# A change to a kernel

A Trainium2 kernel in Tile. Each change is traced through the code before it is run; then its result is given, and at the end why.

## The inputs

From the reference program:

~~~python
D_MODEL = 1024
BATCH = 1
SEQ = 2048
DEPTH = 1
DEC_BATCH = 8
DEC_SEQ = 8
PAST_LEN = 2048
PAGE_SIZE = 128
HEAD_DIM = 64
MIX_WIDTH = D_MODEL
A_W = MIX_WIDTH // 2
B_W = MIX_WIDTH - A_W
H_ATTN = A_W // HEAD_DIM
H_RWKV = B_W // HEAD_DIM
BRANCHES = ((128, 1), (512, 4), (2048, 16))
MAX_WINDOW = 2048
MAX_DIL = 16
Q_BLOCK = 128
NUM_BUCKETS = 32
MAX_DISTANCE = 2048
LORA_W = 64
LORA_A = 64
LORA_G = 160
N_SHIFT = 3 * B_W + LORA_W + LORA_A + LORA_G
N_IN = 3 * A_W + N_SHIFT
D_FF = 4 * D_MODEL
RMS_EPS = 1e-6
GN_EPS = 64e-5
NEG_INF = -1e30
kernel_name = 'hybrid_dilated_attn_rwkv7_step'
f32 = jnp.float32
_drawn_inputs = setup_inputs
def setup_inputs(seed: int = 0) -> dict:
    key = jax.random.key(seed)
    ks = jax.random.split(key, 32)
    L = DEPTH
    lw = min(MAX_WINDOW, PAST_LEN)
    nrm = lambda kk, shape, s: jax.random.normal(kk, shape, f32) * s
    return {
        'x_prompt': nrm(ks[0], (BATCH, SEQ, D_MODEL), 1.0),
        'x_sample': nrm(ks[1], (DEC_BATCH, DEC_SEQ, D_MODEL), 1.0),
        'cache_k_win': nrm(ks[2], (L, DEC_BATCH, lw, H_ATTN, HEAD_DIM), 1.0),
        'cache_v_win': nrm(ks[3], (L, DEC_BATCH, lw, H_ATTN, HEAD_DIM), 1.0),
        'state_wkv': nrm(ks[4], (L, DEC_BATCH, H_RWKV, HEAD_DIM, HEAD_DIM), 0.3),
        'state_shift': nrm(ks[5], (L, DEC_BATCH, N_SHIFT), 1.0),
        'bias_table': nrm(ks[6], (NUM_BUCKETS, H_ATTN), 0.5),
        'ln1_g': 1.0 + nrm(ks[7], (L, D_MODEL), 0.02),
        'w_in': nrm(ks[8], (L, D_MODEL, N_IN), D_MODEL ** -0.5),
        'q_norm_g': 1.0 + nrm(ks[9], (L, HEAD_DIM), 0.02),
        'k_norm_g': 1.0 + nrm(ks[10], (L, HEAD_DIM), 0.02),
        'mu_shift': jax.random.uniform(ks[11], (L, N_SHIFT), f32),
        'w0': jax.random.uniform(ks[12], (L, B_W), f32, -6.0, 1.0),
        'w_lora2': nrm(ks[13], (L, LORA_W, B_W), 0.1),
        'a0': nrm(ks[14], (L, B_W), 0.5),
        'a_lora2': nrm(ks[15], (L, LORA_A, B_W), 0.1),
        'g_lora2': nrm(ks[16], (L, LORA_G, B_W), LORA_G ** -0.5),
        'k_k': 0.85 + nrm(ks[17], (L, B_W), 0.05),
        'k_a': 1.0 + nrm(ks[18], (L, B_W), 0.05),
        'r_k': nrm(ks[19], (L, H_RWKV, HEAD_DIM), 0.1),
        'lnx_g': 1.0 + nrm(ks[20], (L, B_W), 0.02),
        'lnx_b': nrm(ks[21], (L, B_W), 0.02),
        'w_out': nrm(ks[22], (L, D_MODEL, D_MODEL), D_MODEL ** -0.5),
        'ln2_g': 1.0 + nrm(ks[23], (L, D_MODEL), 0.02),
        'w_mlp1': nrm(ks[24], (L, D_MODEL, D_FF), D_MODEL ** -0.5),
        'w_mlp2': nrm(ks[25], (L, D_FF, D_MODEL), D_FF ** -0.5),
    }
def setup_inputs(seed=0):
    import zlib
    import numpy as np
    out = dict(_drawn_inputs(seed))
    spreads = {}
    factors = {'q_norm_g': 154.715,
     'lnx_g': 21.77,
     'lnx_b': 23.059,
     'ln2_g': 9.632,
     'bias_table': 7.164,
     'r_k': 5.125}
    for name, (base, spread) in spreads.items():
        noise = np.random.default_rng([zlib.crc32(name.encode()), seed]).standard_normal(out[name].shape)
        drawn = base * np.exp(spread * noise) if base else spread * noise
        out[name] = __import__('jax').numpy.asarray(drawn.astype(out[name].dtype))
    for name, factor in factors.items():
        out[name] = (out[name] * factor).astype(out[name].dtype)
    return out
~~~

## The kernel

This version passes the check below. Parts that the changes do not touch are left out, as marked.

~~~python
from contextlib import ExitStack
import math
import numpy as np
import concourse.bass as bass
import concourse.tile as tile
from concourse import mybir
F32 = mybir.dt.float32
F32R = mybir.dt.float32r
AF = mybir.ActivationFunctionType
ALU = mybir.AluOpType
AX = mybir.AxisListType
PSUM = bass.MemoryType.PSUM
DRAM = bass.MemoryType.DRAM
P = 128
D = 1024
KT = D // P
T = 2048
NS = 64
NG = 4
GT = 512
UT = 256
C = 32
DECAY = math.exp(-0.5)
NEG = -1e30
def bc(ap, axis, n):
    a = ap.unsqueeze(axis)
    shape = list(a.shape)
    shape[axis] = n
    return a.broadcast_to(shape)
def host_inputs(inp):
# ... lines 31 to 47 left out
    def fm(a, n):
        z = np.zeros(n * P, np.float32)
        z[:a.size] = np.asarray(a).ravel()
        return f(z.reshape(n, P).T)
# ... lines 52 to 55 left out
    out["qkg"] = f(np.stack([np.tile(inp["q_norm_g"][0], 2), np.tile(inp["k_norm_g"][0], 2)], 1))
    out["lw"] = f(inp["w_lora2"][0])
    out["la"] = f(inp["a_lora2"][0])
    out["lg"] = f(inp["g_lora2"][0])
    ss = np.zeros((15 * P, 8), np.float32)
    ss[:1824] = inp["state_shift"][0].T
    out["shift0"] = f(ss.reshape(15, P, 8).transpose(1, 0, 2))
    s0 = inp["state_wkv"][0].transpose(3, 0, 1, 2).reshape(64, 8, 4, 2, 64)
    out["wkv0"] = f(s0.transpose(3, 0, 1, 2, 4).reshape(P, 8, 4, 64))
    out["ident"] = np.eye(P, dtype=np.float32)
    ii = np.arange(P)
    out["blk1"] = f((ii[:, None] // 64) == (ii[None, :] // 64))
    out["sel2"] = f((ii[:, None] // 64) == np.arange(2)[None, :])
    s = np.arange(64)[:, None] % 32
    t = np.arange(64)[None, :]
    m = np.where(t < 32, s < t, s <= t - 32)
    out["cmask"] = f(np.concatenate([m, m], 0))
    out["eye2"] = f(np.concatenate([np.eye(64), np.eye(64)], 0))
    tab = np.concatenate([np.asarray(inp["bias_table"]), np.ones((1, 8))], 0)
    out["btab"] = f(tab)
    out["oneh"] = _onehot()
    sl = np.zeros((16, 4, P), np.float32)
    for ty in range(2):
# ... lines 79 to 83 left out
    for g in range(4):
        for ty in range(2):
            for c in range(4):
                d2[:, g, ty, 4 * ty + c] = pp[:, 0] // 8 == 4 * g + c
    out["mcon"] = f(np.concatenate([pp // 32 == np.arange(4), pp % 32 == np.arange(32), pp % 8 == np.arange(8), d2.reshape(P, 256)], 1))
    out["wsel"] = sl
    kc, vc = inp["cache_k_win"][0], inp["cache_v_win"][0]
# ... lines 91 to 99 left out
def _bucket(dist):
    dist = np.maximum(dist, 0)
    large = 16 + (np.log(np.maximum(dist, 1) / 16) / math.log(2048 / 16) * 16).astype(np.int32)
    return np.where(dist < 16, dist, np.minimum(large, 31)).astype(np.int32)
BRANCH = ((128, 1), (512, 4), (2048, 16))
def _onehot():
    z = np.zeros((33, 3, 384), np.float32)
    for b, (w, d) in enumerate(BRANCH):
        for x in range(384):
            j = 255 - x
            if 0 <= j <= 128:
                z[_bucket(np.array(j * d)), b, x] = 1
            else:
                z[32, b, x] = NEG
    return z
def _sample_onehot():
    z = np.zeros((33, 3 * 528 + 1544), np.float32)
    def put(col, dist, d):
        j = dist // d
        if dist % d == 0 and 0 <= j <= 128:
            z[_bucket(np.array(dist)), col] = 1
        else:
            z[32, col] = NEG
# ... lines 123 to 128 left out
OUTS = {
# ... lines 130 to 138 left out
def build(tc, I, O, dbg=None, upto=9):
    nc = tc.nc
    ctx = ExitStack()
    with ctx:
        _build(ctx, tc, nc, I, O, dbg or {}, upto)
def _build(ctx, tc, nc, I, O, dbg, upto):
    V, S, PE, G = nc.vector, nc.scalar, nc.tensor, nc.gpsimd
    def stt(out, in0, scalar, in1, op0, op1):
        V.scalar_tensor_tensor(out=out, in0=in0, scalar=scalar, in1=in1, op0=op0, op1=op1)
    def tsc(out, in0, s1, s2, op0, op1):
        V.tensor_scalar(out, in0, s1, s2, op0, op1)
    def tt(out, a, b, op):
        V.tensor_tensor(out, a, b, op)
    def act(out, in_, func, bias=0.0, scale=1.0, **kw):
        S.activation(out, in_, func, bias=bias, scale=scale, **kw)
    def pool(**kw):
        if kw.get("space") is not DRAM:
            kw["reuse_waits"] = "tile"
        return tc.tile_pool(**kw)
    const = ctx.enter_context(pool(name="const", bufs=1))
    dram = ctx.enter_context(pool(name="dram", bufs=1, space=DRAM))
    dat = ctx.enter_context(pool(name="dat", bufs=2, space=DRAM))
    ident = const.tile([P, P], F32, name="ident")
    nc.sync.dma_start(out=ident, in_=I["ident"])
    ones = const.tile([P, P], F32, name="ones")
    G.memset(ones, 1.0)
    mhalf = const.tile([P, 32], F32, name="mhalf")
    G.memset(mhalf, -0.5)
    ph1 = ExitStack()
    c1 = ph1.enter_context(pool(name="c1", bufs=1))
    def cload(name, shape=None, eng=nc.sync):
        t = c1.tile(list(I[name].shape) if shape is None else shape, F32, name="c_" + name)
        eng.dma_start(out=t, in_=I[name])
        return t
    blk1 = cload("blk1")
    ln1 = cload("ln1")
    mu = cload("mu")
    pv = const.tile(list(I["pv"].shape), F32, name="c_pv")
    nc.sync.dma_start(out=pv, in_=I["pv"])
    qkg = cload("qkg")
    sel2 = cload("sel2")
    cmask = cload("cmask")
    rmask = c1.tile([P, 256], mybir.dt.bfloat16, name="rmask")
    G.memset(rmask, 1.0)
    G.memset(rmask[:, 0:256:C], 0.0)
    mu1 = c1.tile([P, 15], F32, name="mu1")
    tsc(mu1, mu, -1.0, 1.0, ALU.mult, ALU.add)
    w0h = c1.tile([P, 4], F32, name="w0h")
    tsc(w0h, pv[:, 0, :], 0.5, None, ALU.mult, ALU.bypass)
    a0h = c1.tile([P, 4], F32, name="a0h")
    tsc(a0h, pv[:, 1, :], 0.5, None, ALU.mult, ALU.bypass)
    hkk = c1.tile([P, 4], F32, name="hkk")
    tsc(hkk, pv[:, 2, :], 0.5, None, ALU.mult, ALU.bypass)
    nkk = c1.tile([P, 4], F32, name="nkk")
    tsc(nkk, pv[:, 2, :], -1.0, None, ALU.mult, ALU.bypass)
    hka = c1.tile([P, 4], F32, name="hka")
    tsc(hka, pv[:, 3, :], 0.5, None, ALU.mult, ALU.bypass)
    oka = c1.tile([P, 4], F32, name="oka")
    tsc(oka, pv[:, 3, :], -0.5, 1.0, ALU.mult, ALU.add)
    kkv, rkv_, lxg, lxb = pv[:, 2, :], pv[:, 4, :], pv[:, 5, :], pv[:, 6, :]
    gq = c1.tile([P, 1], F32, name="gq")
    tsc(gq, qkg[:, 0:1], 0.125, None, ALU.mult, ALU.bypass)
    gk = qkg[:, 1:2]
    shift0 = cload("shift0")
    sho = c1.tile([P, 15, 9], F32, name="sho")
    V.memset(sho, 0.0)
    carry = sho[:, :, 8]
    lws = c1.tile([P, 512], F32R, name="lws")
    las = c1.tile([P, 512], F32R, name="las")
    lwl = c1.tile([P, 512], F32R, name="lwl")
    lgh = c1.tile([P, 512], F32R, name="lgh")
    lgl = c1.tile([P, 512], F32R, name="lgl")
    lgt = c1.tile([96, 512], F32R, name="lgt")
    with pool(name="lt", bufs=1) as lt:
        a = lt.tile([P, 512], F32, name="lwa")
        nc.sync.dma_start(out=a[0:64], in_=I["lw"])
        nc.sync.dma_start(out=a[64:128], in_=I["la"])
        act(lws[0:64], a[0:64], AF.Copy)
        act(lws[64:128], a[0:64], AF.Copy)
        act(las[64:128], a[64:128], AF.Copy)
        act(las[0:64], a[64:128], AF.Copy)
        tt(lwl[0:64], a[0:64], lws[0:64].bitcast(F32), ALU.subtract)
        tt(lwl[64:128], a[64:128], las[64:128].bitcast(F32), ALU.subtract)
        b = lt.tile([P, 512], F32, name="lgb")
        nc.sync.dma_start(out=b, in_=I["lg"][0:128])
        act(lgh, b, AF.Copy)
        tt(lgl, b, lgh.bitcast(F32), ALU.subtract)
        b2 = lt.tile([32, 512], F32, name="lgb2")
        nc.sync.dma_start(out=b2, in_=I["lg"][128:160])
        act(lgt[0:32], b2, AF.Copy)
        act(lgt[32:64], b2, AF.Copy)
        tt(lgt[64:96], b2, lgt[0:32].bitcast(F32), ALU.subtract)
    qhD = dram.tile([4, P, T], F32, name="qhD")
    qlD = dram.tile([4, P, T], F32, name="qlD")
    khD = dram.tile([4, P, T], F32, name="khD")
    klD = dram.tile([4, P, T], F32, name="klD")
    vD = dram.tile([T, 512], F32, name="vD")
    vSD = dram.tile([NS, 512], F32, name="vSD")
    qSD = dram.tile([4, P, NS], F32, name="qSD")
    kSD = dram.tile([4, P, NS], F32, name="kSD")
    xsD = dram.tile([15, P, T + NS], F32, name="xsD")
    mixA = dram.tile([4, P, T + NS], F32, name="mixA")
    mixR = dram.tile([4, P, T + NS], F32, name="mixR")
    rw = ph1.enter_context(pool(name="rw", bufs=1))
    rw2 = ph1.enter_context(pool(name="rw2", bufs=2))
    rw3 = ph1.enter_context(pool(name="rw3", bufs=2))
    drw = ph1.enter_context(pool(name="drw", bufs=2, space=DRAM))
    pms = ph1.enter_context(pool(name="pms", bufs=2, space=PSUM))
    pch = ph1.enter_context(pool(name="pch", bufs=1, space=PSUM))
    ppj = ph1.enter_context(pool(name="ppj", bufs=3, space=PSUM, side="right"))
    prj = ExitStack()
    nt = prj.enter_context(pool(name="nt", bufs=1, side="right"))
    wp = prj.enter_context(pool(name="wp", bufs=2, side="right"))
    NZ = 3
    ND = 4
    zt = [rw.tile([P, 2, 4, 64], F32, name=f"z{i}") for i in range(NZ)]
    for z in zt:
        G.memset(z, 0.0)
    dt_ = [rw.tile([P, 2, 4, 64], F32, name=f"d{i}") for i in range(ND)]
    for d in dt_:
        for p in range(4):
            nc.sync.dma_start(out=d[0:64, 0, p, :], in_=I["eye2"][0:64])
            nc.sync.dma_start(out=d[64:128, 1, p, :], in_=I["eye2"][64:128])
    tz_ = [rw.tile([P, 2, 4, 4, C], F32, name=f"tz{i}") for i in range(2)]
    for z in tz_:
        G.memset(z, 0.0)
    def ms():
        return pms.tile([P, 512], F32, name="ms", tag="ms")
    def cs_():
        return pch.tile([P, 512], F32, name="cs", tag="cs")
    def pj():
        return ppj.tile([P, 512], F32, name="pj", tag="pj")
    def split(src, hi, lo):
        act(hi, src, AF.Copy)
        tt(lo, src, hi.bitcast(F32), ALU.subtract)
    def norm1(g):
        n = GT + NS if g == 0 else GT
        ntile = 5 if g == 0 else 4
        ssq2 = rw2.tile([P, 2, 5], F32, name="ssq")
        V.memset(ssq2, 1.0)
        ssq = ssq2
        for i in range(ntile):
            m, r0 = (P, g * GT + i * P) if i < 4 else (NS, T)
            for hf in range(2):
                xt = wp.tile([P, 512], F32, name="xt", tag="qn", bufs=3)
                nc.sync.dma_start(out=xt[:m], in_=I["xtok"][r0:r0 + m, hf * 512:hf * 512 + 512])
                act(xt[:m], xt[:m], AF.Square, accum_out=ssq[:m, hf, i:i + 1])
        ssq = ssq2[:, 0]
        tt(ssq, ssq, ssq2[:, 1], ALU.add)
        tsc(ssq, ssq, 1.0 / D, 1e-6, ALU.mult, ALU.add)
        rst = rw2.tile([P, 5], F32, name="rst")
        G.tensor_tensor(rst, ssq, mhalf[:, 0:5], ALU.pow)
        rb = [pj(), pj()] if g == 0 else [pj()]
        for i in range(ntile):
            m = P if i < 4 else NS
            dg = rw2.tile([P, P], F32, name="dg")
            tsc(dg[:m, :m], ident[:m, :m], rst[:m, i:i + 1], None, ALU.mult, ALU.bypass)
            PE.matmul(rb[i // 4][:, (i % 4) * P:(i % 4) * P + m], ones[:m], dg[:m, :m], start=True, stop=True)
        nh = nt.tile([P, KT, GT + NS], F32R, name="nh")
        nl = nt.tile([P, KT, GT + NS], F32R, name="nl")
        for k in range(KT):
            xg = wp.tile([P, GT + NS], F32, name="xg", tag="xg", bufs=3)
            nc.sync.dma_start(out=xg[:, :n], in_=I[f"xg{g}"][:, k])
            for b in range(len(rb)):
                c0, c1 = b * 512, min(n, b * 512 + 512)
                stt(xg[:, c0:c1], xg[:, c0:c1], ln1[:, k:k + 1], rb[b][:, :c1 - c0], ALU.mult, ALU.mult)
            split(xg[:, :n], nh[:, k, :n], nl[:, k, :n])
        return nh, nl
    def wpanel(src, m):
        sh = list(src.shape)
        wr = wp.tile(sh, F32, name="wr", tag="wr")
        nc.sync.dma_start(out=wr, in_=src)
        wh = wp.tile(sh, F32R, name="wh", tag="wh", bufs=5)
        wl = wp.tile(sh, F32R, name="wl", tag="wl", bufs=5)
        split(wr[:, :, :m], wh[:, :, :m], wl[:, :, :m])
        return wh, wl
    def rproj(g, j, nh, nl):
        m = 32 if j == 14 else P
        chunks = [(0, 288), (288, 288)] if g == 0 else [(0, 512)]
        pss_ = [pj() for _ in chunks]
        for h in range(2):
            wh, wl = wpanel(I["wr"][j, :, 4 * h:4 * h + 4], m)
            for ps, (c0, n) in zip(pss_, chunks):
                i = 0
                for k in range(4):
                    for a, b in ((wh, nh), (wh, nl), (wl, nh)):
                        PE.matmul(ps[:m, :n], a[:, k, :m], b[:, h * 4 + k, c0:c0 + n], start=(h == 0 and i == 0), stop=(h == 1 and i == 11))
                        i += 1
        dst = wp.tile([P, GT + NS], F32, name="xst", tag="xg", bufs=3)
        for ps, (c0, n) in zip(pss_, chunks):
            np_ = min(c0 + n, GT) - c0
            act(dst[:m, c0:c0 + np_], ps[:m, :np_], AF.Copy, scale=mu1[:m, j:j + 1])
            stt(dst[:m, c0 + 1:c0 + np_], ps[:m, :np_ - 1], mu[:m, j:j + 1], dst[:m, c0 + 1:c0 + np_], ALU.mult, ALU.add)
            stt(dst[:m, c0:c0 + 1], carry[:m, j:j + 1], mu[:m, j:j + 1], dst[:m, c0:c0 + 1], ALU.mult, ALU.add)
            act(carry[:m, j:j + 1], ps[:m, np_ - 1:np_], AF.Copy)
            if c0 + n > GT:
                pss = ps[:m, np_:n].rearrange("p (b i) -> p b i", i=8)
                xo = dst[:m, GT:].rearrange("p (b i) -> p b i", i=8)
                act(xo, pss, AF.Copy, scale=mu1[:m, j:j + 1])
                stt(xo[:, :, 1:8], pss[:, :, 0:7], mu[:m, j:j + 1], xo[:, :, 1:8], ALU.mult, ALU.add)
                stt(xo[:, :, 0], shift0[:m, j, :], mu[:m, j:j + 1], xo[:, :, 0], ALU.mult, ALU.add)
                act(sho[:m, j, 0:8], pss[:, :, 7], AF.Copy)
        nc.sync.dma_start(out=xsD[j, :m, g * GT:(g + 1) * GT], in_=dst[:m, :GT])
        if g == 0:
            nc.sync.dma_start(out=xsD[j, :m, T:], in_=dst[:m, GT:])
    def lora_prep(xl, n):
        th = rw.tile([P, UT], F32, name="th", tag="t0")
        act(th[0:64, :n], xl[0:64, :n], AF.Tanh)
        sw = rw.tile([P, UT], F32R, name="sw")
        act(sw[0:64, :n], th[0:64, :n], AF.Copy)
        tt(sw[64:128, :n], th[0:64, :n], sw[0:64, :n].bitcast(F32), ALU.subtract)
        sa = rw.tile([P, UT], F32R, name="sa")
        act(sa[64:128, :n], xl[64:128, :n], AF.Copy)
        tt(sa[0:64, :n], xl[64:128, :n], sa[64:128, :n].bitcast(F32), ALU.subtract)
        return sw, sa
    def gate_prep(gt, x1, x2, n):
        sgh = rw.tile([P, UT], F32R, name="sgh", tag="t1")
        sgl = rw.tile([P, UT], F32R, name="sgl", tag="t2")
        sgt = rw.tile([96, UT], F32R, name="sgt", tag="t3")
        t = rw.tile([P, UT], F32, name="gt", tag="t0")
# ... lines 359 to 361 left out
        t2 = rw.tile([P, UT], F32, name="gt2", tag="t0")
# ... lines 363 to 375 left out
    def prep(st, p, n, r, k, v, sample):
# ... lines 377 to 384 left out
        t0 = rw.tile([P, UT], F32, name="t0", tag="t0")
# ... lines 386 to 390 left out
        Gm = rw.tile([P, 8, C + 1], F32, name="Gm", tag="Gm")
        G.memset(Gm[:, :nch, 0:1], 1.0)
        act(Gm[:, :nch, 1:], c3(t0[:, :n]), AF.Exp, scale=-DECAY)
        t1 = rw.tile([P, UT], F32, name="t1", tag="t1")
# ... lines 395 to 399 left out
        t2 = rw.tile([P, UT], F32, name="t2", tag="t2")
        act(t2[:, :n], za[:, :n], AF.Tanh, bias=a0h[:, p:p + 1], scale=0.5)
        t3 = rw.tile([P, UT], F32, name="t3", tag="t3")
# ... lines 403 to 407 left out
        for ty, rr in ((0, slice(0, 64)), (1, slice(64, 128))):
# ... lines 409 to 428 left out
        vs = rw.tile([P, 2, P], F32, name="vs", bufs=2)
        act(vs[:, :n // P, :].rearrange("p i f -> p (i f)"), vt[:, :n], AF.Copy)
        nc.sync.dma_start(out=vsc[0:n].rearrange("(i q) f -> q i f", q=P)[:, :, ps_], in_=vs[:, :n // P, :])
    bvD = dram.tile([8, P, 3, 384], F32, name="bvD")
    NSV = 3 * 528 + 1544
    svD = dram.tile([8, 8, NSV], F32, name="svD")
    def bias_vectors():
        btab = c1.tile([33, 8], F32, name="btab")
        nc.sync.dma_start(out=btab, in_=I["btab"])
        bv1 = dram.tile([8, 3, 384], F32, name="bv1")
        def by_distance(src, n):
            oh = wp.tile([P, 512], F32, name="oh", tag="qn", bufs=3)
            nc.sync.dma_start(out=oh[:33, :n], in_=src)
            ps = pj()
            PE.matmul(ps[:8, :n], btab, oh[:33, :n], start=True, stop=True)
            sb = wp.tile([P, 512], F32, name="sb", tag="qn", bufs=3)
            act(sb[:8, :n], ps[:8, :n], AF.Copy)
            return sb
        for b in range(3):
            nc.sync.dma_start(out=bv1[:, b], in_=by_distance(I["oneh"][:, b], 384)[:8, :384])
        for h in range(8):
            nc.sync.dma_start(out=bvD[h].rearrange("p b n -> p (b n)"), in_=bc(bv1[h].rearrange("b n -> (b n)"), 0, P))
        for c in range(0, NSV, 512):
            n = min(512, NSV - c)
            sb = by_distance(I["soneh"][:, c:c + n], n)
            for i in range(8):
                nc.sync.dma_start(out=svD[:, i, c:c + n], in_=sb[:8, :n])
    def new_unit():
        return dict(
            L1=rw2.tile([P, 2, 4, 8, 64], F32, name="L1"),
            BK=rw2.tile([P, 4, 8, 64], F32, name="BK"),
            GC=rw2.tile([P, 4, 8], F32, name="GC"),
            qP=rw2.tile([P, 16], F32, name="qP"),
            b1=rw2.tile([P, 4, UT], F32, name="b1"),
            gt=rw2.tile([P, 4, UT], F32, name="gt"),
            vsc=drw.tile([UT, 512], F32, name="vsc"),
        )
    def core(st, n, sample, g, fill):
# ... lines 467 to 472 left out
        qts = rw2.tile([16, P], F32, name="qts")
        act(qts[:2 * nch], qt[:2 * nch, :P], AF.Copy)
        qd = drw.tile([16, P], F32, name="qd")
        nc.sync.dma_start(out=qd[:2 * nch], in_=qts[:2 * nch])
        qv = rw2.tile([P, C], F32, name="qv")
        nc.sync.dma_start(out=qv[:np_], in_=qd[:2 * nch].rearrange("a (p s) -> (a p) s", s=C))
        mtd = drw.tile([2, nch, 4, C, C], F32, name=f"mtd{nch}")
# ... lines 480 to 493 left out
        mt = rw.tile([P, C, C], F32, name="mt", tag="mt")
        nc.sync.dma_start(out=mt[:np_], in_=mtd.rearrange("y c p s t -> (y c p) s t"))
        for ty, r0 in ((0, 64), (1, 0)):
            G.memset(L1[r0:r0 + C, ty, :, :nch, :C], 0.0)
        def dprep(c, ci):
            tp = cs_()
            tpv = tp.rearrange("p (a f) -> p a f", a=4)
            for p in range(4):
                PE.transpose(tpv[:, p, :], BK[:, p, c:c + 2, :].rearrange("p c t -> p (c t)"), ident)
            de, do = dt_[ci % ND], dt_[(ci + 1) % ND]
            act(de[64:128, 0], tpv[0:64, :, 0:64], AF.Copy)
            act(de[0:64, 1], tpv[0:64, :, 64:128], AF.Copy)
            act(do[64:128, 0], tpv[64:128, :, 0:64], AF.Copy)
            act(do[0:64, 1], tpv[64:128, :, 64:128], AF.Copy)
        def vload(c, ci):
            z = zt[ci % NZ]
            vv = vsc[c * C:(c + 1) * C].rearrange("t (p f) -> t p f", p=4)
            nc.sync.dma_start(out=z[96:128, 0], in_=vv[:, :, 0:64])
            nc.sync.dma_start(out=z[32:64, 1], in_=vv[:, :, 64:128])
            if sample:
                nc.sync.dma_start(out=z[0:64, 0], in_=I["wkv0"][0:64, c])
                nc.sync.dma_start(out=z[64:128, 1], in_=I["wkv0"][64:128, c])
# ... lines 516 to 521 left out
        xt = mt
        tmp = rw.tile([P, 256], F32, name="itmp")
        L = 8 if sample else C
# ... lines 525 to 531 left out
        xtd = drw.tile([2, nch, 4, C, C], F32, name=f"xtd{nch}")
        nc.sync.dma_start(out=xtd.rearrange("y c p s t -> (y c p) s t"), in_=xt[:np_])
        def tload(c, ci):
            tz = tz_[(ci // 4) % 2]
            for p in range(4):
                for ty in range(2):
                    nc.sync.dma_start(out=tz[32 * p:32 * p + 32, ty, p], in_=xtd[ty, c:c + 4, p].rearrange("c s t -> s c t"))
        tload(0, ci0)
        fill(7)
        def norm(c, yps):
            y8 = yps.rearrange("p c t f -> p (c t) f")
            mean = rw2.tile([P, 8], F32, name="mean")
            V.tensor_reduce(mean, y8, AX.X, ALU.add)
            tsc(mean, mean, 1.0 / 64, None, ALU.mult, ALU.bypass)
            yc = rw.tile([P, 8, 64], F32, name="yc", tag="w", bufs=3)
            tt(yc, y8, bc(mean, 2, 64), ALU.subtract)
            yield
            ysq = rw.tile([P, 8, 64], F32, name="ysq", tag="w", bufs=3)
            act(ysq, yc, AF.Square)
            yield
            var = rw2.tile([P, 8], F32, name="var")
            V.tensor_reduce(var, ysq, AX.X, ALU.add)
            tsc(var, var, 1.0 / 64, 64e-5, ALU.mult, ALU.add)
            rs = rw2.tile([P, 8], F32, name="rs")
# ... lines 556 to 564 left out
            mo = rw.tile([P, 4, P], F32, name="mo", tag="w", bufs=3)
# ... lines 566 to 582 left out
        def slot(n):
            for it in pend[:1]:
                if next(it, 0) == 0:
                    pend.remove(it)
            fill(n)
        yps = None
        for c in range(nch):
# ... lines 590 to 592 left out
            pu = pch.tile([P, 512], F32, name="pu")
# ... lines 594 to 599 left out
            pq = rw2.tile([P, 2, 64], F32, name="pq")
# ... lines 601 to 613 left out
            if sample:
                so = rw.tile([P, 4, 64], F32, name="so", tag="w", bufs=3)
# ... lines 616 to 623 left out
            if c % 4 == 0:
                yps = pch.tile([P, 4, 2, 64], F32, name="yps")
# ... lines 626 to 628 left out
            if c + 2 < nch:
                vload(c + 2, ci + 2)
            if c % 4 == 2 and c + 2 < nch:
                tload(c + 2, ci + 2)
            if c % 4 == 3:
# ... lines 634 to 638 left out
    def proj(g):
        nh, nl = norm1(g)
        for j in (12, 13, 14, 4, 0, 8, 5, 1, 9, 6, 2, 10, 7, 3, 11):
            rproj(g, j, nh, nl)
        return nh, nl
    def unit(g):
        st = new_unit()
        def load(j, tag):
            t = rw3.tile([P, UT], F32, name=tag, tag=tag)
            m = 32 if j == 14 else P
            nc.sync.dma_start(out=t[:m], in_=xsD[j, :m, g * UT:(g + 1) * UT])
            return t
        st["lora"] = lora_prep(load(12, "xr"), UT)
        x1, x2 = load(13, "xk"), load(14, "xv")
        gate_prep(st["gt"], x1, x2[:32], UT)
        for p in range(4):
            k, r, v = load(4 + p, "xk"), load(p, "xr"), load(8 + p, "xv")
            prep(st, p, UT, r, k, v, False)
        return st
    def sample_unit():
        st = new_unit()
        pad = lambda ap: ap.rearrange("p (b i) -> p b i", i=C)[:, :, :8]
        cmp_ = lambda ap: ap.rearrange("p (b i) -> p b i", i=8)
        def padded(j, tag):
            c = rw3.tile([P, NS], F32, name="xsc", bufs=2)
            nc.sync.dma_start(out=c, in_=xsD[j, :, T:])
            t = rw3.tile([P, UT], F32, name=tag, tag=tag)
            G.memset(t, 0.0)
            G.tensor_copy(pad(t), cmp_(c))
            return t
        st["lora"] = lora_prep(padded(12, "xr"), 256)
        x1 = rw3.tile([P, UT], F32, name="xk", tag="xk")
        nc.sync.dma_start(out=x1[:, :NS], in_=xsD[13, :, T:])
        nc.sync.dma_start(out=x1[:32, NS:2 * NS], in_=xsD[14, :32, T:])
        gate_prep(st["gt"], x1[:, :NS], x1[:32, NS:2 * NS], NS)
        for p in range(4):
            k, r, v = padded(4 + p, "xk"), padded(p, "xr"), padded(8 + p, "xv")
            prep(st, p, 256, r, k, v, True)
        return st
    def qkv(g, nh, nl):
        ntile = 5 if g == 0 else 4
        for cp in range(6):
# ... lines 681 to 694 left out
            if cp >= 4:
                for i in range(ntile):
                    m = P if i < 4 else NS
                    vo = wp.tile([P, 256], F32, name="vo", tag="vo")
# ... lines 699 to 709 left out
            ss = wp.tile([P, 5, 4], F32, name="qss")
            qn = []
            for i in range(0, ntile, 2):
                t = wp.tile([P, 2, 256], F32, name="qn", tag="qn", bufs=3)
# ... lines 714 to 719 left out
            for i in range(0, ntile, 2):
                m, w = (P, 2) if i < 4 else (NS, 1)
                sq = wp.tile([P, 2, 256], F32, name="qsq", tag="xg", bufs=3)
# ... lines 723 to 725 left out
            rs = wp.tile([P, 5, 4], F32, name="qrs")
# ... lines 727 to 730 left out
            for pp in range(2):
# ... lines 732 to 736 left out
                hi = wp.tile([P, 512], F32R, name="qhi", tag="xg", bufs=3)
                act(hi, tp, AF.Copy, scale=gg)
                lo = wp.tile([P, 512], F32R, name="qlo", tag="xg", bufs=3)
# ... lines 740 to 743 left out
                if not isq:
                    ko = wp.tile([P, 512], F32, name="ko", tag="xg", bufs=3)
                    act(ko, tp, AF.Copy, scale=gg)
                    nc.sync.dma_start(out=O["o_kT"][p, :, g * GT:(g + 1) * GT], in_=ko)
            if g == 0:
# ... lines 749 to 751 left out
                for pp in range(2):
                    PE.transpose(t2[:, pp * NS:(pp + 1) * NS], qn[2][:NS, 0, pp * P:(pp + 1) * P], ident[:NS, :NS])
                qs_ = wp.tile([P, 2, NS], F32, name="qks", tag="vo")
                act(qs_.rearrange("p a t -> p (a t)"), t2[:, :2 * NS], AF.Copy, scale=gg)
# ... lines 756 to 759 left out
    def pump(it):
        def fill(n):
            for _ in range(n):
                next(it, None)
        return fill
    nhl = proj(0)
# ... lines 766 to 770 left out
    for g in range(NG):
        for u in (2 * g, 2 * g + 1):
            core(unit(u), UT, False, u, lambda n: None)
        qkv(g, *nhl)
        if g + 1 < NG:
            nhl = proj(g + 1)
            if g + 2 == NG:
                nc.sync.dma_start(out=O["o_shift"], in_=sho)
    prj.close()
    ph1.close()
    ph2 = ExitStack()
    kq = ph2.enter_context(pool(name="kq", bufs=9, side="right"))
    ar = ph2.enter_context(pool(name="ar", bufs=1, side="right"))
    ae = ph2.enter_context(pool(name="ae", bufs=1))
    at = ph2.enter_context(pool(name="at", bufs=1))
    sat = ph2.enter_context(pool(name="sat", bufs=1))
    ppo = ph2.enter_context(pool(name="ppo", bufs=1, space=PSUM, side="right"))
    psc = ph2.enter_context(pool(name="psc", bufs=3, space=PSUM, side="right"))
    ppt = ph2.enter_context(pool(name="ppt", bufs=2, space=PSUM))
    pax = ph2.enter_context(pool(name="pax", bufs=2, space=PSUM))
    def cols(ap, b, i, both):
        if b == 0:
            return ap[:, (i - both) * P:(i + 1) * P]
        if b == 1:
            g, q = i // 4, i % 4
            return ap[:, (g - both) * 512 + q:(g + 1) * 512:4]
        return ap[:, i:T:16]
    def evac(dst, src):
        evac.n += 1
        if evac.n % 2 == 0:
            act(dst, src, AF.Copy)
        else:
            V.tensor_copy(dst, src)
    evac.n = 0
    def kq_load(p):
        klo = kq.tile([P, T], F32R, name="klo", tag="kq")
        K = []
        for ty in range(2):
            rr = slice(ty * 64, ty * 64 + 64)
            kst = kq.tile([P, T], F32R, name=f"kst{ty}", tag="kq")
            qst = kq.tile([P, T], F32R, name=f"qst{ty}", tag="kq")
# ... lines 812 to 817 left out
    def bias_load(p, b):
        bts = []
        for ty in range(2):
            bt = ae.tile([P, 256], F32, name=f"bt{b}{ty}")
            nc.sync.dma_start(out=bt, in_=bass.AP(tensor=bvD.tensor, offset=bvD.offset + (2 * p + ty) * P * 1152 + b * 384 + 127, ap=[[1151, P], [1, 256]]))
            bts.append(bt)
        return bts
    def v_loads():
        for p in range(4):
            fs = slice(p * P, (p + 1) * P)
            for b in range(3):
                sv = vD.rearrange(("(i m) f -> m i f", "(g m q) f -> m g q f", "(m r) f -> m r f")[b], **({"m": P}, {"m": P, "q": 4}, {"r": 16})[b])
                for grp in range(4):
                    vt = ar.tile([P, 4, P], F32, name="vt", bufs=4)
                    nc.sync.dma_start(out=vt, in_=sv[:, grp, :, fs] if b == 1 else sv[:, grp * 4:grp * 4 + 4, fs])
                    yield vt
    vgen = v_loads()
    vq = []
    def next_v():
        while len(vq) < 3:
            v = next(vgen, None)
            if v is None:
                break
            vq.append(v)
        return vq.pop(0)
    def attention(p, pump, ahead):
        K, klo = ahead.pop(("kq", p))
        st = at.tile([P, 2, 3, 4, 2, 4], F32, name="st", bufs=2)
        ob = [at.tile([P, T], F32, name=f"ob{b}", bufs=2 if b == 0 else 1) for b in range(3)]
        for b in range(3):
# ... lines 848 to 854 left out
            for grp in range(4):
                vp, vt = vt, next_v()
                o = ppo.tile([P, 512], F32, name="o")
                for t2 in range(0, 4, 2 if b < 2 else 4):
# ... lines 859 to 861 left out
                    for ty in range(2):
                        kst, qst = K[ty]
                        rr = slice(ty * 64, ty * 64 + 64)
                        ps = psc.tile([P, 512], F32, name="sc")
                        e = ae.tile([P, 512], F32, name="e", bufs=4)
# ... lines 867 to 885 left out
                    for e, blocks in work:
                        pt = ppt.tile([P, 512], F32, name="pt")
                        pts = at.tile([P, 512], F32, name="pts", bufs=4)
# ... lines 889 to 907 left out
    def merge(p, ob, st):
        for ty in range(2):
# ... lines 910 to 913 left out
        sw = at.tile([P, 6, P], F32, name="sw")
        ps = pax.tile([P, 512], F32, name="ax", tag="ax")
# ... lines 916 to 927 left out
        ps = pax.tile([P, 512], F32, name="ax", tag="ax")
# ... lines 929 to 933 left out
        def nat(x, b):
            v = sw[:, 2 * b + x]
            return v if b == 0 else v.rearrange("c (q n) -> c n q", q=(0, 4, 16)[b])
        def alike(ap, b):
            return ap if b == 0 else ap.rearrange("c (n q) -> c n q", q=(0, 4, 16)[b])
        nall = at.tile([P, P], F32, name="nall")
# ... lines 940 to 942 left out
        sc = at.tile([P, 3, P], F32, name="scw")
# ... lines 944 to 947 left out
        dn = at.tile([P, P], F32, name="dn")
        dm = at.tile([P, P], F32, name="dm")
# ... lines 950 to 957 left out
        wh = at.tile([P, 2, 3, P], F32R, name="wh2", tag="sw")
        act(wh[:, 0], sc, AF.Copy)
        tt(wh[:, 1], sc, wh[:, 0].bitcast(F32), ALU.subtract)
        wD = dat.tile([6, 4, 8, P], F32, name="wD")
        for g in range(4):
            nc.sync.dma_start(out=wD[:, g].rearrange("a r n -> r a n"), in_=wh[32 * g:32 * g + 8].rearrange("p x b n -> p (x b) n").bitcast(F32))
        wr = at.tile([16, 3, 512], F32R, name="wrow")
# ... lines 965 to 968 left out
        for g in range(4):
            cs = slice(g * 512, (g + 1) * 512)
            for b in range(3):
                ps = pax.tile([P, 512], F32, name="ax", tag="ax")
# ... lines 973 to 982 left out
    wsel = at.tile([16, 4, P], F32R, name="wsel")
    wsel0 = at.tile([16, 4, P], F32, name="wsel0", tag="pts", bufs=4)
    nc.sync.dma_start(out=wsel0, in_=I["wsel"])
    act(wsel, wsel0, AF.Copy)
    mcon = at.tile([P, 300], F32, name="mcon")
# ... lines 988 to 990 left out
    zst = at.tile([P, 2, 4, 4, 32], F32, name="zst")
    G.memset(zst, 0.0)
    mv2 = at.tile([P, 2, 2, 4, 4, 8], F32, name="mv2")
    sbias = sat.tile([P, 136 + 520 + 1288], F32, name="sbias")
# ... lines 995 to 997 left out
        r0 = 32 * (h // 2) + 8 * (h % 2)
# ... lines 999 to 1004 left out
    qSs = sat.tile([P, 4, NS], F32, name="qSs", tag="pts", bufs=2)
    nc.sync.dma_start(out=qSs, in_=qSD.rearrange("h p t -> p h t"))
    kSs = sat.tile([P, 4, NS], F32, name="kSs")
    nc.sync.dma_start(out=kSs, in_=kSD.rearrange("h p t -> p h t"))
    qbd = sat.tile([P, 8, 4, 32], F32, name="qbd")
    G.memset(qbd, 0.0)
    for ty in range(2):
        rr = slice(ty * 64, ty * 64 + 64)
        for p in range(4):
            G.tensor_copy(qbd[rr, :, p, ty * 8:ty * 8 + 8], qSs[rr, p].rearrange("p (b i) -> p b i", i=8))
    attS = sat.tile([P, 4, NS], F32, name="attS")
    def sample_attention(b):
        pr = sat.tile([P, 136 + 520 + 1288], F32, name="pr")
        p1, p4, p16 = pr[:, 0:136], pr[:, 136:656], pr[:, 656:]
        nm = sat.tile([P, 3], F32, name="snm", bufs=2)
        dn = sat.tile([P, 3], F32, name="sdn", bufs=2)
# ... lines 1021 to 1027 left out
        for k0, n, parts in runs:
            ps = psc.tile([P, 512], F32, name="sc")
            for p in range(4):
                kt = sat.tile([P, 512], F32, name="kt", bufs=4)
# ... lines 1032 to 1042 left out
        al = sat.tile([P, 1], F32, name="sal", bufs=2)
        V.tensor_reduce(al, nm, AX.X, ALU.min)
        w = sat.tile([P, 3], F32, name="sw3", bufs=2)
# ... lines 1046 to 1055 left out
        o = pax.tile([P, 512], F32, name="ax", tag="ax")
        blocks = [(i * P, P, i) for i in range(4)] + [(520 + i * P, P, 4 + i) for i in range(6)] + [(512, 8, None)]
        for q0 in range(0, 11, 4):
            bl = blocks[q0:q0 + 4]
            pt = ppt.tile([P, 512], F32, name="pt")
            pts = sat.tile([P, 512], F32, name="pts", bufs=2)
# ... lines 1062 to 1069 left out
            for y, (c0, n, kb) in enumerate(bl):
                if kb is None:
                    vt = sat.tile([P, 512], F32, name="vSs", tag="vtS", bufs=3)[:8]
                    nc.sync.dma_start(out=vt, in_=vSD[b * 8:b * 8 + 8])
                else:
                    vt = sat.tile([P, 512], F32, name="vtS", bufs=3)
# ... lines 1076 to 1079 left out
        os_ = sat.tile([P, P], F32, name="os")
        act(os_, o[:, :P], AF.Copy)
        yield
        tp = ppt.tile([P, 512], F32, name="pt")
        PE.transpose(tp[:, :P], os_, ident)
        for ty in range(2):
# ... lines 1086 to 1088 left out
    def late(n):
        for _ in range(n):
            yield
    def chain(*its):
        for it in its:
            yield from it
# ... lines 1095 to 1097 left out
        def pump():
            for it, n in zip(streams, (2, 2)):
                for _ in range(n):
                    next(it, None)
# ... lines 1102 to 1114 left out
    NT = T + NS
# ... lines 1116 to 1119 left out
    h = hp.tile([P, KT, NT], F32, name="h")
    ln2 = hp.tile([P, KT], F32, name="ln2")
    nc.sync.dma_start(out=ln2, in_=I["ln2"])
    ssq = [hp.tile([P, 9], F32, name=f"ssq{i}") for i in range(2)]
    rst = [hp.tile([P, 9], F32, name=f"rst{i}") for i in range(2)]
    for t in ssq:
        V.memset(t, 1.0)
    def mpanel(src):
        wr = mw.tile([P, 4, P], F32, name="wr", tag="wr", bufs=4)
        nc.sync.dma_start(out=wr, in_=src)
        wh = mw.tile([P, 4, P], F32R, name="wh", tag="wh", bufs=4)
        wl = mw.tile([P, 4, P], F32R, name="wl", tag="wl", bufs=4)
        split(wr, wh, wl)
        return wh, wl
    def square_sums(i, ps):
        c0 = i * P if i < 9 else 1088 + (i - 9) * P
        m = NS if i == 8 else P
        sa = mw.tile([P, 4, P], F32, name="sq", tag="mt2")
        sb = mw.tile([P, 4, P], F32, name="sq", tag="mt2")
# ... lines 1139 to 1149 left out
    with pool(name="wo", bufs=1) as wo, pool(name="wo2", bufs=2) as wo2, pool(name="pwo", bufs=5, space=PSUM) as pwo, pool(name="pst", bufs=1, space=PSUM) as pst:
        woh = wo.tile([P, KT, D], F32R, name="woh")
        wol = wo.tile([P, KT, D], F32R, name="wol")
        order = (4, 5, 6, 7, 0, 1, 2, 3)
        for k in order:
            for o in range(0, D, 512):
                wr = wo2.tile([P, 512], F32, name="wor", bufs=3)
# ... lines 1157 to 1161 left out
        for n in (424, 422, 422, 422, 422):
            mh = wo2.tile([P, KT, 424], F32R, name="mh", bufs=1)
            ml = wo2.tile([P, KT, 424], F32R, name="ml", bufs=1)
            for k in order:
                src = (mixA if k < 4 else mixR)[k % 4]
                mr = wo2.tile([P, 424], F32, name="mr", bufs=3)
# ... lines 1168 to 1173 left out
            for o in range(KT):
                xt = wo2.tile([P, 424], F32, name="xr3")
                nc.sync.dma_start(out=xt[:, :n], in_=I["xh"][:, o, c0:c0 + n])
                ps = pwo.tile([P, 512], F32, name="pwo")
# ... lines 1178 to 1184 left out
            while tile_ < 17 and ends[tile_] <= c0 < NT:
                square_sums(tile_, pst.tile([P, 512], F32, name="pst"))
                tile_ += 1
    with pool(name="mm", bufs=1) as mm, pool(name="pm1", bufs=4, space=PSUM) as pm1, pool(name="pm2", bufs=4, space=PSUM) as pm2:
        def normed(half):
            base, ns = halves[half]
            nh_ = sum(ns)
            mh = mm.tile([P, KT, 1088], F32R, name="mmh")
            ml = mm.tile([P, KT, 1088], F32R, name="mml")
            nb = (nh_ + P - 1) // P
            step = 3 if half == 0 else 4
            for i0 in range(0, nb, step):
                rb = pm1.tile([P, 512], F32, name="pm1")
                n = 0
                for i in range(i0, min(nb, i0 + step)):
                    m = min(P, nh_ - i * P)
                    dg = mw.tile([P, P], F32, name="dg2")
# ... lines 1202 to 1204 left out
                for k in range(KT):
                    t = mw.tile([P, 512], F32, name="mt2")
# ... lines 1207 to 1211 left out
        while tile_ < 17:
            square_sums(tile_, pm2.tile([P, 512], F32, name="pm2"))
            tile_ += 1
        for half, (base, ns) in enumerate(halves):
            mh, ml = nxt
            offs = [sum(ns[:i]) for i in range(len(ns))]
            for fc in range(8):
                hs = []
                for f in range(4):
                    fh = mm.tile([P, 1088], F32R, name="fh", bufs=4)
                    fl = mm.tile([P, 1088], F32R, name="fl", bufs=4)
                    pss = [pm1.tile([P, 512], F32, name="pm1") for _ in ns]
# ... lines 1224 to 1231 left out
                    for ps, c0, n in zip(pss, offs, ns):
                        r = mw.tile([P, 512], F32, name="rl", tag="rl")
# ... lines 1234 to 1239 left out
                for o in range(KT):
                    wh, wl = mpanel(I["w2"][fc, o])
                    for c0, n in zip(offs, ns):
                        ps = pm2.tile([P, 512], F32, name="pm2")
# ... lines 1244 to 1253 left out
def kernel(**inputs):
    import concourse.bacc as bacc
    from concourse.bass_utils import run_bass_kernel_spmd
    host = host_inputs({k: np.asarray(v) for k, v in inputs.items()})
    nc = bacc.Bacc("TRN2", target_bir_lowering=False, num_devices=1)
    I = {n: nc.dram_tensor("in_" + n, a.shape, mybir.dt.from_np(a.dtype), kind="ExternalInput").ap() for n, a in host.items()}
    O = {n: nc.dram_tensor("out_" + n, sh, F32, kind="ExternalOutput").ap() for n, sh in OUTS.items()}
    with tile.TileContext(nc, schedule_with_timeline_sim=True) as tc:
        build(tc, I, O)
    r = run_bass_kernel_spmd(nc, [{"in_" + n: a for n, a in host.items()}], core_ids=[0])
    return outputs({n: np.asarray(r.results[0]["out_" + n]) for n in OUTS})
# ... lines 1265 to 1280 left out
        f(np.stack([wkv(a) for a in o["o_wkvs"]])[None]),
# ... lines 1282 to 1284 left out
~~~

## The check

Each version is built for the chip and then run in the instruction-level simulator with its race detector on. The run must end, and the outputs must be finite and agree with the reference within bounds. A version can fail by a data race, a semaphore race, a deadlock, NaN or inf, wrong values, a read of memory that it has not written, or a refusal by the build. The simulator fills memory that was never written with NaN and refuses most reads of bytes that still belong to an earlier tile. Tile gives a tile its slot at its first write; tiles of one tag take their slots in the order in which the code first writes them, while other ready work may be reordered; a deadlock over slots is found when the kernel is built.

## Change 1, to the kernel above

~~~diff
--- before.py
+++ after.py
@@ -70,7 +70,6 @@
     t = np.arange(64)[None, :]
     m = np.where(t < 32, s < t, s <= t - 32)
     out["cmask"] = f(np.concatenate([m, m], 0))
-    out["eye2"] = f(np.concatenate([np.eye(64), np.eye(64)], 0))
     tab = np.concatenate([np.asarray(inp["bias_table"]), np.ones((1, 8))], 0)
     out["btab"] = f(tab)
     out["oneh"] = _onehot()
@@ -159,75 +158,17 @@
     dram = ctx.enter_context(pool(name="dram", bufs=1, space=DRAM))
     dat = ctx.enter_context(pool(name="dat", bufs=2, space=DRAM))
     ident = const.tile([P, P], F32, name="ident")
-    nc.sync.dma_start(out=ident, in_=I["ident"])
     ones = const.tile([P, P], F32, name="ones")
     G.memset(ones, 1.0)
     mhalf = const.tile([P, 32], F32, name="mhalf")
     G.memset(mhalf, -0.5)
     ph1 = ExitStack()
     c1 = ph1.enter_context(pool(name="c1", bufs=1))
+    ln1 = c1.tile([P, KT], F32, name="ln1")
     def cload(name, shape=None, eng=nc.sync):
         t = c1.tile(list(I[name].shape) if shape is None else shape, F32, name="c_" + name)
         eng.dma_start(out=t, in_=I[name])
         return t
-    blk1 = cload("blk1")
-    ln1 = cload("ln1")
-    mu = cload("mu")
-    pv = const.tile(list(I["pv"].shape), F32, name="c_pv")
-    nc.sync.dma_start(out=pv, in_=I["pv"])
-    qkg = cload("qkg")
-    sel2 = cload("sel2")
-    cmask = cload("cmask")
-    rmask = c1.tile([P, 256], mybir.dt.bfloat16, name="rmask")
-    G.memset(rmask, 1.0)
-    G.memset(rmask[:, 0:256:C], 0.0)
-    mu1 = c1.tile([P, 15], F32, name="mu1")
-    tsc(mu1, mu, -1.0, 1.0, ALU.mult, ALU.add)
-    w0h = c1.tile([P, 4], F32, name="w0h")
-    tsc(w0h, pv[:, 0, :], 0.5, None, ALU.mult, ALU.bypass)
-    a0h = c1.tile([P, 4], F32, name="a0h")
-    tsc(a0h, pv[:, 1, :], 0.5, None, ALU.mult, ALU.bypass)
-    hkk = c1.tile([P, 4], F32, name="hkk")
-    tsc(hkk, pv[:, 2, :], 0.5, None, ALU.mult, ALU.bypass)
-    nkk = c1.tile([P, 4], F32, name="nkk")
-    tsc(nkk, pv[:, 2, :], -1.0, None, ALU.mult, ALU.bypass)
-    hka = c1.tile([P, 4], F32, name="hka")
-    tsc(hka, pv[:, 3, :], 0.5, None, ALU.mult, ALU.bypass)
-    oka = c1.tile([P, 4], F32, name="oka")
-    tsc(oka, pv[:, 3, :], -0.5, 1.0, ALU.mult, ALU.add)
-    kkv, rkv_, lxg, lxb = pv[:, 2, :], pv[:, 4, :], pv[:, 5, :], pv[:, 6, :]
-    gq = c1.tile([P, 1], F32, name="gq")
-    tsc(gq, qkg[:, 0:1], 0.125, None, ALU.mult, ALU.bypass)
-    gk = qkg[:, 1:2]
-    shift0 = cload("shift0")
-    sho = c1.tile([P, 15, 9], F32, name="sho")
-    V.memset(sho, 0.0)
-    carry = sho[:, :, 8]
-    lws = c1.tile([P, 512], F32R, name="lws")
-    las = c1.tile([P, 512], F32R, name="las")
-    lwl = c1.tile([P, 512], F32R, name="lwl")
-    lgh = c1.tile([P, 512], F32R, name="lgh")
-    lgl = c1.tile([P, 512], F32R, name="lgl")
-    lgt = c1.tile([96, 512], F32R, name="lgt")
-    with pool(name="lt", bufs=1) as lt:
-        a = lt.tile([P, 512], F32, name="lwa")
-        nc.sync.dma_start(out=a[0:64], in_=I["lw"])
-        nc.sync.dma_start(out=a[64:128], in_=I["la"])
-        act(lws[0:64], a[0:64], AF.Copy)
-        act(lws[64:128], a[0:64], AF.Copy)
-        act(las[64:128], a[64:128], AF.Copy)
-        act(las[0:64], a[64:128], AF.Copy)
-        tt(lwl[0:64], a[0:64], lws[0:64].bitcast(F32), ALU.subtract)
-        tt(lwl[64:128], a[64:128], las[64:128].bitcast(F32), ALU.subtract)
-        b = lt.tile([P, 512], F32, name="lgb")
-        nc.sync.dma_start(out=b, in_=I["lg"][0:128])
-        act(lgh, b, AF.Copy)
-        tt(lgl, b, lgh.bitcast(F32), ALU.subtract)
-        b2 = lt.tile([32, 512], F32, name="lgb2")
-        nc.sync.dma_start(out=b2, in_=I["lg"][128:160])
-        act(lgt[0:32], b2, AF.Copy)
-        act(lgt[32:64], b2, AF.Copy)
-        tt(lgt[64:96], b2, lgt[0:32].bitcast(F32), ALU.subtract)
     qhD = dram.tile([4, P, T], F32, name="qhD")
     qlD = dram.tile([4, P, T], F32, name="qlD")
     khD = dram.tile([4, P, T], F32, name="khD")
@@ -256,9 +197,9 @@
         G.memset(z, 0.0)
     dt_ = [rw.tile([P, 2, 4, 64], F32, name=f"d{i}") for i in range(ND)]
     for d in dt_:
-        for p in range(4):
-            nc.sync.dma_start(out=d[0:64, 0, p, :], in_=I["eye2"][0:64])
-            nc.sync.dma_start(out=d[64:128, 1, p, :], in_=I["eye2"][64:128])
+        for ty in range(2):
+            rr = slice(ty * 64, ty * 64 + 64)
+            G.tensor_copy(d[rr, ty], bc(ident[rr, rr], 1, 4))
     tz_ = [rw.tile([P, 2, 4, 4, C], F32, name=f"tz{i}") for i in range(2)]
     for z in tz_:
         G.memset(z, 0.0)
@@ -277,8 +218,16 @@
         ssq2 = rw2.tile([P, 2, 5], F32, name="ssq")
         V.memset(ssq2, 1.0)
         ssq = ssq2
+        if g == 0:
+            xb = nt.tile([P, KT, GT + NS], F32, name="xb", tag="nl").rearrange("p k t -> p (k t)")
         for i in range(ntile):
             m, r0 = (P, g * GT + i * P) if i < 4 else (NS, T)
+            if g == 0 and i < 4:
+                xt = xb[:, i * D:(i + 1) * D]
+                nc.sync.dma_start(out=xt, in_=I["xtok"][r0:r0 + m])
+                act(xt, xt, AF.Square, accum_out=ssq[:, 0, i:i + 1])
+                V.memset(ssq[:, 1, i:i + 1], 0.0)
+                continue
             for hf in range(2):
                 xt = wp.tile([P, 512], F32, name="xt", tag="qn", bufs=3)
                 nc.sync.dma_start(out=xt[:m], in_=I["xtok"][r0:r0 + m, hf * 512:hf * 512 + 512])
@@ -286,6 +235,9 @@
         ssq = ssq2[:, 0]
         tt(ssq, ssq, ssq2[:, 1], ALU.add)
         tsc(ssq, ssq, 1.0 / D, 1e-6, ALU.mult, ALU.add)
+        if g == 0:
+            nc.sync.dma_start(out=ln1, in_=I["ln1"])
+            nc.sync.dma_start(out=ident, in_=I["ident"])
         rst = rw2.tile([P, 5], F32, name="rst")
         G.tensor_tensor(rst, ssq, mhalf[:, 0:5], ALU.pow)
         rb = [pj(), pj()] if g == 0 else [pj()]
@@ -636,8 +588,7 @@
         while pend:
             slot(1)
     core.count = 0
-    def proj(g):
-        nh, nl = norm1(g)
+    def proj(g, nh, nl):
         for j in (12, 13, 14, 4, 0, 8, 5, 1, 9, 6, 2, 10, 7, 3, 11):
             rproj(g, j, nh, nl)
         return nh, nl
@@ -762,7 +713,64 @@
             for _ in range(n):
                 next(it, None)
         return fill
-    nhl = proj(0)
+    nhl = norm1(0)
+    mu = cload("mu")
+    shift0 = cload("shift0")
+    mu1 = c1.tile([P, 15], F32, name="mu1")
+    tsc(mu1, mu, -1.0, 1.0, ALU.mult, ALU.add)
+    sho = c1.tile([P, 15, 9], F32, name="sho")
+    V.memset(sho, 0.0)
+    carry = sho[:, :, 8]
+    pv = const.tile(list(I["pv"].shape), F32, name="c_pv")
+    nc.sync.dma_start(out=pv, in_=I["pv"])
+    qkg = cload("qkg")
+    blk1 = cload("blk1")
+    sel2 = cload("sel2")
+    cmask = cload("cmask")
+    rmask = c1.tile([P, 256], mybir.dt.bfloat16, name="rmask")
+    G.memset(rmask, 1.0)
+    G.memset(rmask[:, 0:256:C], 0.0)
+    w0h = c1.tile([P, 4], F32, name="w0h")
+    tsc(w0h, pv[:, 0, :], 0.5, None, ALU.mult, ALU.bypass)
+    a0h = c1.tile([P, 4], F32, name="a0h")
+    tsc(a0h, pv[:, 1, :], 0.5, None, ALU.mult, ALU.bypass)
+    hkk = c1.tile([P, 4], F32, name="hkk")
+    tsc(hkk, pv[:, 2, :], 0.5, None, ALU.mult, ALU.bypass)
+    nkk = c1.tile([P, 4], F32, name="nkk")
+    tsc(nkk, pv[:, 2, :], -1.0, None, ALU.mult, ALU.bypass)
+    hka = c1.tile([P, 4], F32, name="hka")
+    tsc(hka, pv[:, 3, :], 0.5, None, ALU.mult, ALU.bypass)
+    oka = c1.tile([P, 4], F32, name="oka")
+    tsc(oka, pv[:, 3, :], -0.5, 1.0, ALU.mult, ALU.add)
+    kkv, rkv_, lxg, lxb = pv[:, 2, :], pv[:, 4, :], pv[:, 5, :], pv[:, 6, :]
+    gq = c1.tile([P, 1], F32, name="gq")
+    tsc(gq, qkg[:, 0:1], 0.125, None, ALU.mult, ALU.bypass)
+    gk = qkg[:, 1:2]
+    lws = c1.tile([P, 512], F32R, name="lws")
+    las = c1.tile([P, 512], F32R, name="las")
+    lwl = c1.tile([P, 512], F32R, name="lwl")
+    lgh = c1.tile([P, 512], F32R, name="lgh")
+    lgl = c1.tile([P, 512], F32R, name="lgl")
+    lgt = c1.tile([96, 512], F32R, name="lgt")
+    a_ = wp.tile([P, 512], F32, name="lwa", tag="qn", bufs=3)
+    nc.sync.dma_start(out=a_[0:64], in_=I["lw"])
+    nc.sync.dma_start(out=a_[64:128], in_=I["la"])
+    act(lws[0:64], a_[0:64], AF.Copy)
+    act(lws[64:128], a_[0:64], AF.Copy)
+    act(las[64:128], a_[64:128], AF.Copy)
+    act(las[0:64], a_[64:128], AF.Copy)
+    tt(lwl[0:64], a_[0:64], lws[0:64].bitcast(F32), ALU.subtract)
+    tt(lwl[64:128], a_[64:128], las[64:128].bitcast(F32), ALU.subtract)
+    b_ = wp.tile([P, 512], F32, name="lgb", tag="qn", bufs=3)
+    nc.sync.dma_start(out=b_, in_=I["lg"][0:128])
+    act(lgh, b_, AF.Copy)
+    tt(lgl, b_, lgh.bitcast(F32), ALU.subtract)
+    b2 = wp.tile([P, 512], F32, name="lgb2", tag="qn", bufs=3)[:32]
+    nc.sync.dma_start(out=b2, in_=I["lg"][128:160])
+    act(lgt[0:32], b2, AF.Copy)
+    act(lgt[32:64], b2, AF.Copy)
+    tt(lgt[64:96], b2, lgt[0:32].bitcast(F32), ALU.subtract)
+    proj(0, *nhl)
     bias_vectors()
     core(sample_unit(), UT, True, -1, lambda n: None)
     z = zt[core.count % NZ]
@@ -773,7 +781,7 @@
             core(unit(u), UT, False, u, lambda n: None)
         qkv(g, *nhl)
         if g + 1 < NG:
-            nhl = proj(g + 1)
+            nhl = proj(g + 1, *norm1(g + 1))
             if g + 2 == NG:
                 nc.sync.dma_start(out=O["o_shift"], in_=sho)
     prj.close()
~~~

### Trace

1. The diff, hunk by hunk.
 - `host_inputs`: the `eye2` entry is dropped.
 - Constants: the `ident` load is removed from the top. `ln1` becomes a bare `c1.tile([P, KT])`. The loads, scalar preparations and LoRA splits (pool `lt`) move down.
 - `dt_`: eight DMAs per tile become two `G.tensor_copy` from `ident`.
 - `norm1`: for g == 0 a tile `xb` of tag `nl` in pool `nt` (bufs=1) receives four [P,1024] loads. `ssq[:,1,i]` is zeroed.
 - `norm1`: the `ln1` and `ident` loads are placed after the ssq arithmetic.
 - `proj` takes `nh, nl`.
 - Main: `norm1(0)`, then the moved constants, with the LoRA staging in `wp` tag `qn`, then `proj(0, *nhl)`.
 - The later call becomes `proj(g + 1, *norm1(g + 1))`.

2. `ident`: who writes it before the first read? In the new program order `ones` and `mhalf` are set, then come the DRAM tiles, the pools, `zt` memsets, and then the loop
 `G.tensor_copy(d[rr, ty], bc(ident[rr, rr], 1, 4))`.
 The only write of `ident` is `nc.sync.dma_start(out=ident, in_=I["ident"])` inside `norm1`, under `if g == 0`. `norm1` is defined after the `dt_` loop and first called at `nhl = norm1(0)`, near the end of the function body. Python executes the copy for d0, ty 0 first, when `ident` has no write in the trace.

3. Could the dependency tracking place the copy behind the load? Dependencies are taken from access history in trace order: a read traced before a write makes the later write wait on the read (WAR), never the reverse. A tile gets its slot at its first write; here the first access is a read. So all eight copies (four tiles, two halves) read `ident` before its load. Either the tile has no slot at that read and the build stops, or the read meets never-written bytes, which the simulator holds as NaN. No `tc.add_manual_dep` or other line reverses the order. The printed lines contain no earlier write: the hunk deletes the old one directly below `ident = const.tile(...)`. This is a read of memory that nothing has written.

4. Are the operands of that copy otherwise legal? `d[rr, ty]` is [64, 4, 64]; `bc(ident[rr, rr], 1, 4)` unsqueezes to [64,1,64] and broadcasts to [64,4,64]. Both start at partition 0 or 64, both in SBUF, on GpSimd. For ty=1, `ident[64:128, 64:128]` is the 64-identity, equal to the old `eye2[64:128]`. The values would be right if `ident` were loaded; only the order is at fault.

5. `ln1`: same question. Its DMA stands in `norm1` for g == 0 before the `for k in range(KT)` loop that reads `ln1[:, k:k + 1]`. Its tile shape [P, 8] replaces `list(I["ln1"].shape)`; the host line for `ln1` is left out, while its column use `ln1[:, k:k+1]` for k 0..7 fits [P, 8]. This one has its writer ahead of its reader. In `norm1`, the `dg` products that read `ident` also come after its DMA. Later calls with g > 0 reuse both, which live in `c1` and `const`.

6. `xb` in tag `nl`, bufs=1: [P, 8, 576] F32 is 4608 floats per partition, and the four slices cover columns 0..4095. The tag's later tile `nl` is F32R of the same shape, 18432 bytes, so the slot size does not grow. First writes: `xb` at the i=0 DMA, then `nl` in the k=0 split. Does `nl` wait on something that waits on it? Its wait is for release of `xb`, whose last reader is the Square of i=3; `rst`, `dg`, `rb` follow from that, and none needs `nl`. The slot cycle resolves. `nl` of the next group likewise follows `qkv(g, *nhl)`.

7. `ssq` for i < 4: `ssq` is still the whole `ssq2` there, so `ssq[:, 0, i:i + 1]` takes the full-row accumulation, and `V.memset(ssq[:, 1, i:i + 1], 0.0)` clears the 1.0 that `V.memset(ssq2, 1.0)` put there. The sum is then the row total. For i=4 both halves are written by the old path for rows 0..63; rows 64..127 keep 1+1, finite under the pow. That hunk's arithmetic holds.

8. Closure names. `mu`, `mu1`, `carry`, `shift0`, `sho`, `pv`, `blk1`, `cmask`, `lws` and the rest are locals of `_build` bound before `proj(0, *nhl)` calls the inner functions that read them. `norm1` reads `ln1`, `mhalf`, `ones`, `ident`, and the first of these is bound early. `norm1` has its own local `c1` (`c0, c1 = b * 512, ...`), which shadows the pool only inside it. `carry` reads `sho` after `V.memset(sho, 0.0)`.

9. LoRA staging in `qn`: `lwa`, `lgb`, `lgb2` at 2 KiB each share three slots with `xt`; their readers are the copies and subtractions beside them, so each is released without waiting on a later `qn` tile. The write `act(lws[64:128], a_[0:64], ...)` is unchanged in form. The call of `bias_vectors`, which uses `c1` as the pool, stays after these lines. Nothing here fails.

10. Weighing. The moved scalars, `xb` and `qn` staging hold. The `ident` read in the `dt_` loop precedes its only write on every schedule, because the order is fixed by the trace. Whether the tool names it when the read is recorded or the simulator meets it as unwritten bytes, its kind is a read of memory never written. NaN in an output would be a later consequence of the same read, and a build refusal a different label for it. The forecast is a failure by that read.

Verdict before the run: it reads memory that it has not written, or goes out of bounds (chance of passing: 3 in 100).

### Result

The version read memory that it had not written, or went out of bounds.

~~~text
RuntimeError: Attempt to read data for sbuf tensor ident_62 (id: 6) accessed memory that's uninitialized
~~~

## Trying a fix

Steps 2 and 3 found it: `ident_62` in the message is the tile `ident`, which the `dt_` copies read before `norm1` loads it. The copies must follow that load. Placed after `norm1(0)`, they precede their first user, `core`, and the late load survives.

~~~diff
--- before.py
+++ after.py
@@ -197,8 +197,4 @@
         G.memset(z, 0.0)
     dt_ = [rw.tile([P, 2, 4, 64], F32, name=f"d{i}") for i in range(ND)]
-    for d in dt_:
-        for ty in range(2):
-            rr = slice(ty * 64, ty * 64 + 64)
-            G.tensor_copy(d[rr, ty], bc(ident[rr, rr], 1, 4))
     tz_ = [rw.tile([P, 2, 4, 4, C], F32, name=f"tz{i}") for i in range(2)]
     for z in tz_:
@@ -715,4 +711,8 @@
         return fill
     nhl = norm1(0)
+    for d in dt_:
+        for ty in range(2):
+            rr = slice(ty * 64, ty * 64 + 64)
+            G.tensor_copy(d[rr, ty], bc(ident[rr, rr], 1, 4))
     mu = cload("mu")
     shift0 = cload("shift0")
~~~

All eight copies now have the DMA of `ident` as an earlier write, so each waits for it, and the blocks of `d` are filled before `dprep` and the chunk matmuls. Tile shapes and pools are unchanged, so no space is added. The remaining risk is a fault that the first stop hid, in the shared `nl` slot, the `qn` staging or a left-out reader of a moved constant. Steps 5 to 9 make that small. Chance of passing: 89 in 100.

The patched version passed the check.

The pass confirms that the copies, recorded after the load of `ident`, are ordered behind it; the patched version was not run on a chip. The patch cures the fault, adds only the needed order and keeps the late load and the dropped `eye2`. Just before `core(sample_unit(), UT, True, -1, lambda n: None)` would serve too. The forecast's "chunk matmuls" stand in left-out lines.

## Why change 1 failed

The rule comes from the language's dependency tracking: edges follow the access history in program order, so a read recorded before a write is never made to wait for it. Before the change the `dt_` blocks were loaded by DMA from `eye2`, and `ident` was loaded right below its declaration.

A chip would be harmed too (not run): the copies would take whatever bytes SBUF held into the diagonal blocks of `dt_`, which the printed `dprep` lines do not rewrite.

The trace in hindsight. The forecast was right. Step 2 decided it by finding the first call of `norm1` below the loop, and step 3 closed it with the direction of the dependency; both findings hold. One detail of step 2 is false: `nhl = norm1(0)` does not stand near the end of the function body but about the middle, with the whole of `ph2` and the output and MLP code after it; what counts is that it stands below the `dt_` loop.

The result settles the doubt left in steps 3 and 10: the simulator refused the read as uninitialized. The patched version keeps `ln1`, `xb`, the `ssq` clearing and the `qn` staging, so what steps 5 to 9 conclude for them agrees with a passing run, though no run tested any of them alone. Step 5 rested in part on the left-out host line for `ln1`.

To carry over. When a change moves a constant's load to a later place in program order, for instance into a function called later, find every reader recorded before that place, including setup code that the same change has newly made a reader.
